# A change to a kernel

A Trainium2 kernel in Tile. Each change is traced through the code before it is run; then its result is given, and at the end why.

## The inputs

From the reference program:

~~~python
D_MODEL = 1024
BATCH = 1
SEQ = 512
DEPTH = 1
MEM_LEN = 256
HEAD_DIM = 64
ATTN_WIDTH = D_MODEL // 2
N_Q_HEADS = ATTN_WIDTH // HEAD_DIM
N_KV_HEADS = N_Q_HEADS // 4
Q_PER_KV = N_Q_HEADS // N_KV_HEADS
WINDOW = 128
BLOCK = 128
CONV_CH = D_MODEL // 4
CONV_WIDTH = 31
MEM_WIDTH = D_MODEL // 4
N_MEM_HEADS = MEM_WIDTH // HEAD_DIM
MIX_WIDTH = ATTN_WIDTH + CONV_CH + MEM_WIDTH
ROPE_THETA = 500000.0
ROPE_DIM = HEAD_DIM // 4
D_FF = 256 * math.ceil(8 * D_MODEL / 3 / 256)
EPS = 1e-6
Q_COLS = N_Q_HEADS * HEAD_DIM
KV_COLS = N_KV_HEADS * HEAD_DIM
GLU_COLS = 2 * CONV_CH
MQ_COLS = N_MEM_HEADS * HEAD_DIM
IN_COLS = Q_COLS + 2 * KV_COLS + GLU_COLS + MQ_COLS
SPLITS = [Q_COLS, Q_COLS + KV_COLS, Q_COLS + 2 * KV_COLS, Q_COLS + 2 * KV_COLS + GLU_COLS]
kernel_name = "hymba_conformer_swa_sink_memory_layer"
_drawn_inputs = setup_inputs
def setup_inputs(seed: int = 0) -> dict:
    key = jax.random.key(seed)
    ks = jax.random.split(key, 32)
    f32 = jnp.float32
    def w(k, shape, fan_in):
        return jax.random.normal(k, shape, f32) * (fan_in ** -0.5)
    def gain(k, shape):
        return 1.0 + 0.05 * jax.random.normal(k, shape, f32)
    L = DEPTH
    start = jax.random.randint(ks[2], (BATCH, 1), 0, 1024, dtype=jnp.int32)
    positions = start + jnp.arange(SEQ, dtype=jnp.int32)[None, :]
    return {
        "x": jax.random.normal(ks[0], (BATCH, SEQ, D_MODEL), f32),
        "mem": jax.random.normal(ks[1], (BATCH, MEM_LEN, D_MODEL), f32),
        "positions": positions,
        "g_ffn1": gain(ks[3], (L, D_MODEL)),
        "w_ffn1_gate": w(ks[4], (L, D_MODEL, D_FF), D_MODEL),
        "w_ffn1_up": w(ks[5], (L, D_MODEL, D_FF), D_MODEL),
        "w_ffn1_down": w(ks[6], (L, D_FF, D_MODEL), D_FF),
        "g_mix": gain(ks[7], (L, D_MODEL)),
        "w_in": w(ks[8], (L, D_MODEL, IN_COLS), D_MODEL),
        "g_q": gain(ks[9], (L, HEAD_DIM)),
        "g_k": gain(ks[10], (L, HEAD_DIM)),
        "sinks": 0.5 * jax.random.normal(ks[11], (L, N_Q_HEADS), f32),
        "w_dw": w(ks[12], (L, CONV_WIDTH, CONV_CH), CONV_WIDTH),
        "b_dw": 0.02 * jax.random.normal(ks[13], (L, CONV_CH), f32),
        "g_conv_ln": gain(ks[14], (L, CONV_CH)),
        "b_conv_ln": 0.02 * jax.random.normal(ks[15], (L, CONV_CH), f32),
        "g_mem": gain(ks[16], (L, D_MODEL)),
        "w_mem_kv": w(ks[17], (L, D_MODEL, 2 * MQ_COLS), D_MODEL),
        "g_mq": gain(ks[18], (L, HEAD_DIM)),
        "g_mk": gain(ks[19], (L, HEAD_DIM)),
        "w_out": w(ks[20], (L, MIX_WIDTH, D_MODEL), MIX_WIDTH),
        "g_ffn2": gain(ks[21], (L, D_MODEL)),
        "w_ffn2_gate": w(ks[22], (L, D_MODEL, D_FF), D_MODEL),
        "w_ffn2_up": w(ks[23], (L, D_MODEL, D_FF), D_MODEL),
        "w_ffn2_down": w(ks[24], (L, D_FF, D_MODEL), D_FF),
    }
def setup_inputs(seed=0):
    import zlib
    import numpy as np
    out = dict(_drawn_inputs(seed))
    spreads = {}
    factors = {'g_ffn1': 2.764,
     'g_mix': 3.065,
     'g_q': 8.0,
     'g_k': 8.0,
     'sinks': 200.0,
     'b_dw': 19.486,
     'g_conv_ln': 15.702,
     'b_conv_ln': 41.492,
     'g_mem': 8.0,
     'g_mq': 8.0,
     'g_mk': 8.0,
     'g_ffn2': 2.888}
    for name, (base, spread) in spreads.items():
        noise = np.random.default_rng([zlib.crc32(name.encode()), seed]).standard_normal(out[name].shape)
        drawn = base * np.exp(spread * noise) if base else spread * noise
        out[name] = __import__('jax').numpy.asarray(drawn.astype(out[name].dtype))
    for name, factor in factors.items():
        out[name] = (out[name] * factor).astype(out[name].dtype)
    return out
~~~

## The kernel

This version passes the check below.

~~~python
import math
from contextlib import ExitStack
import numpy as np
import concourse.bass as bass
import concourse.tile as tile
from concourse import mybir
F32 = mybir.dt.float32
F32R = mybir.dt.float32r
BF16 = mybir.dt.bfloat16
I32 = mybir.dt.int32
AF = mybir.ActivationFunctionType
ALU = mybir.AluOpType
AX = mybir.AxisListType
P = 128
T = 512
KT = 8
NF = 22
NB = 4
ML = 256
HD = 64
EPS = 1e-6
TAPS = 31
QSCALE = HD ** -0.5
C_G1, C_GM, C_G2, C_GMEM = 0, 8, 16, 24
C_GQ, C_GK, C_GMQ, C_GMK = 32, 33, 34, 35
C_BDW, C_GLN, C_BLN = 36, 38, 40
C_WDW = 42
C_SINK = C_WDW + 2 * TAPS
C_INVF = C_SINK + 8
C_N = C_INVF + 1
STARTS = [[0], [1], [2, 3], [4, 5], [6, 7]]
N_WARM = 11
PUMPS = [2, 4, 1, 2, 2, 2, 2, 2, 2, 2, 2, 2, 3, 2, 31]
ON_DVE = [(0, 1), (0, 1), (0,), (), (0, 1, 2, 3), (0,)]
DOWN_CUTS = [(0, 8), (8, 16), (16, 22)]
class Weights:
    def __init__(self, nc, pool, chunks, dma_ahead, conv_ahead, bufs):
        self.nc, self.pool, self.chunks = nc, pool, chunks
        self.dma_ahead, self.conv_ahead, self.bufs = dma_ahead, conv_ahead, bufs
        self.raw, self.split, self.piece = {}, {}, {}
        self.by_hand = 2
        self.loaded = self.done = self.at = 0
    def load_to(self, n):
        while self.loaded < min(n, len(self.chunks)):
            i = self.loaded
            ap = self.chunks[i]
            cols = ap.shape[1]
            raw = self.pool.tile([P, 1024], F32, tag="wraw", name=f"wraw{i}", bufs=self.bufs[0])
            self.raw[i] = (raw, cols)
            if i >= self.by_hand:
                self.nc.sync.dma_start(raw[:, :cols], ap)
            self.loaded += 1
    def split_to(self, n):
        nc = self.nc
        while self.done < min(n, len(self.chunks)):
            i = self.done
            self.load_to(i + 1)
            raw, cols = self.raw.pop(i)
            hi = self.pool.tile([P, 1024], F32R, tag="whi", name=f"whi{i}", bufs=self.bufs[1])
            lo = self.pool.tile([P, 1024], F32R, tag="wlo", name=f"wlo{i}", bufs=self.bufs[2])
            if i < self.by_hand:
                self.piece[i] = (raw, hi, lo)
            else:
                nc.scalar.copy(hi[:, :cols], raw[:, :cols])
                nc.vector.tensor_tensor(lo[:, :cols], raw[:, :cols], hi[:, :cols].bitcast(F32), op=ALU.subtract)
            self.split[i] = (hi, lo, cols)
            self.done += 1
            if i >= self.by_hand:
                self.load_to(i + 1 + self.dma_ahead)
    def load_piece(self, i, c):
        self.nc.sync.dma_start(self.piece[i][0][:, c], self.chunks[i][:, c])
    def split_piece(self, i, c):
        raw, hi, lo = self.piece[i]
        self.nc.scalar.copy(hi[:, c], raw[:, c])
        self.nc.vector.tensor_tensor(lo[:, c], raw[:, c], hi[:, c].bitcast(F32), op=ALU.subtract)
    def next(self):
        i = self.at
        self.at += 1
        self.split_to(i + 1 + self.conv_ahead)
        hi, lo, cols = self.split.pop(i)
        return hi, lo
def layer(tc, ctx, a):
    nc = tc.nc
    PE, ACT, DVE, POOL = nc.tensor, nc.scalar, nc.vector, nc.gpsimd
    keep = ctx.enter_context(tc.tile_pool(name="keep", bufs=1))
    wpool = ctx.enter_context(tc.tile_pool(name="wpool", bufs=1))
    tmp = ctx.enter_context(tc.tile_pool(name="tmp", bufs=1))
    psum = ctx.enter_context(tc.tile_pool(name="psum", bufs=1, space=bass.MemoryType.PSUM))
    uid = [0]
    def nm(s):
        uid[0] += 1
        return f"{s}_{uid[0]}"
    def mm_bank():
        return psum.tile([P, T], F32, tag="mm", name=nm("mm"), bufs=4)
    def sc_bank():
        return psum.tile([P, T], F32, tag="sc", name=nm("sc"), bufs=2)
    def tp_bank():
        return psum.tile([P, T], F32, tag="tp", name=nm("tp"), bufs=2)
    def work():
        return tmp.tile([P, T], F32, tag="t", name=nm("t"), bufs=5)
    def small(n):
        return tmp.tile([P, n], F32, tag=f"s{n}", name=nm("s"), bufs=6)
    chunks = []
    wgu1 = a["wgu1"]
    wgu2 = a["wgu2"]
    def gu(w, f, j):
        return w[f, j].rearrange("p k m -> p (k m)")
    for f in range(NF):
        for j in range(2):
            chunks.append(gu(wgu1, f, j))
        if f == 7:
            for t in range(2):
                chunks.append(a["wmk"][t].rearrange("p k m -> p (k m)"))
            for c in range(2):
                chunks.append(a["wmv"][:, 4 * c : 4 * c + 4].rearrange("p k m -> p (k m)"))
    for d in range(KT):
        for lo, hi in DOWN_CUTS:
            chunks.append(a["wd1"][d, :, lo:hi].rearrange("p k m -> p (k m)"))
    for t in range(12):
        chunks.append(a["win"][t].rearrange("p k m -> p (k m)"))
    for d in range(6):
        chunks.append(a["wout_a"][d].rearrange("p k m -> p (k m)"))
    for n, lo, hi in (("b", 0, 4), ("b", 4, 6), ("c", 0, 4), ("c", 4, 8)):
        chunks.append(a["wout_" + n][:, lo:hi].rearrange("p d k m -> p (d k m)"))
    for d in range(6, KT):
        chunks.append(a["wout_z"][d - 6].rearrange("p k m -> p (k m)"))
    for f in range(NF):
        for j in range(2):
            chunks.append(gu(wgu2, f, j))
    for d in range(KT):
        for lo, hi in DOWN_CUTS:
            chunks.append(a["wd2"][d, :, lo:hi].rearrange("p k m -> p (k m)"))
    W = Weights(nc, wpool, chunks, dma_ahead=3, conv_ahead=1, bufs=(4, 3, 3))
    par = keep.tile([P, C_N], F32, name="par")
    ident = keep.tile([P, P], F32, name="ident")
    x = keep.tile([P, KT, T], F32, name="x")
    xh = keep.tile([P, KT, T], F32R, name="xh")
    xl = keep.tile([P, KT, T], F32R, name="xl")
    nc.scalar.dma_start(par, a["par"])
    warm = tmp.tile([P, T], BF16, tag="t", name="warm", bufs=5)
    DVE.memset(warm, 0.0)
    wact = small(4)
    DVE.memset(wact, 0.0)
    ACT.activation(wact, wact, AF.Silu)
    wps = tp_bank()
    for i in range(N_WARM):
        PE.matmul(wps, warm[:, :P], warm, start=True, stop=True)
    W.split_to(2)
    for ks in STARTS:
        nc.sync.dma_start(x[:, ks[0] : ks[-1] + 1], a["xT"][:, ks[0] : ks[-1] + 1])
        for i in range(2):
            W.load_piece(i, slice(ks[0] * P, (ks[-1] + 1) * P))
    W.load_to(4)
    nc.scalar.dma_start(ident, a["ident"])
    posi = keep.tile([P, T], I32, name="posi")
    ones = keep.tile([P, 1], F32, name="ones")
    DVE.memset(ones, 1.0)
    pair = keep.tile([P, 2], F32, name="pair")
    DVE.memset(pair, 0.0)
    DVE.memset(pair[0:64, 0:1], 1.0)
    DVE.memset(pair[64:128, 1:2], 1.0)
    avg = keep.tile([P, P], F32, name="avg")
    DVE.memset(avg, 1.0 / 256.0)
    rb = keep.tile([P, T], F32, name="rb")
    rtok = keep.tile([P, NB], F32, name="rtok")
    rtok2 = keep.tile([P, NB], F32, name="rtok2")
    def rsqrt(out, v, shape):
        n = int(np.prod(shape[1:]))
        h = small(n)[:, :n]
        yy = small(n)[:, :n]
        if len(shape) == 3:
            h = h.rearrange("p (a b) -> p a b", b=shape[2])
            yy = yy.rearrange("p (a b) -> p a b", b=shape[2])
        DVE.tensor_scalar(out.bitcast(I32), v.bitcast(I32), -0.5, float(0x5F3759DF), op0=ALU.mult, op1=ALU.add)
        DVE.tensor_scalar(h, v, -0.5, None, op0=ALU.mult)
        for _ in range(3):
            DVE.tensor_tensor(yy, out, out, op=ALU.mult)
            DVE.tensor_tensor(yy, yy, h, op=ALU.mult)
            DVE.scalar_tensor_tensor(out, yy, 1.5, out, op0=ALU.add, op1=ALU.mult)
    def mm3(ps, wh, wl, ks, hi, lo, first, last, woff=0):
        for i, k in enumerate(ks):
            w = slice((k - woff) * P, (k - woff + 1) * P)
            PE.matmul(ps, wh[:, w], hi(k), start=first and i == 0, stop=False)
            PE.matmul(ps, wh[:, w], lo(k), start=False, stop=False)
            PE.matmul(ps, wl[:, w], hi(k), start=False, stop=last and i == len(ks) - 1)
    xhk = lambda k: xh[:, k]
    xlk = lambda k: xl[:, k]
    def scaled_split(d, gcol):
        g = par[:, gcol + d : gcol + d + 1]
        ACT.activation(xh[:, d], x[:, d], AF.Identity, scale=g)
        DVE.scalar_tensor_tensor(xl[:, d], x[:, d], g, xh[:, d].bitcast(F32), op0=ALU.mult, op1=ALU.subtract)
    class Norm:
        def __init__(self):
            self.sum = None
        def add(self, d, on_pool=False):
            sq = work() if d else tmp.tile([P, T], F32, tag="sqsum", name=nm("sqsum"), bufs=1)
            if on_pool:
                POOL.tensor_tensor(sq, x[:, d], x[:, d], op=ALU.mult)
            else:
                ACT.activation(sq, x[:, d], AF.Square)
            if d == 0:
                self.sum = sq
            elif d < KT - 1:
                POOL.tensor_tensor(self.sum, self.sum, sq, op=ALU.add)
            else:
                DVE.tensor_tensor(self.sum, self.sum, sq, op=ALU.add)
        def stats(self):
            self.ps = tp_bank()
            for b in range(NB):
                PE.matmul(self.ps[:, b : b + 1], self.sum[:, b * P : (b + 1) * P], ones, start=True, stop=True)
            v = small(NB)
            DVE.tensor_scalar(v, self.ps[:, :NB], 1.0 / 1024.0, EPS, op0=ALU.mult, op1=ALU.add)
            rsqrt(rtok, v, (P, NB))
            self.bc = work()
            DVE.tensor_copy(
                self.bc.rearrange("p (b m) -> p b m", b=NB), rtok.unsqueeze(2).to_broadcast([P, NB, P])
            )
        def spread(self):
            ps = tp_bank()
            for b in range(NB):
                s = slice(b * P, (b + 1) * P)
                PE.transpose(ps[:, s], self.bc[:, s], ident)
            DVE.tensor_copy(rb, ps)
    def ffn(hpool, norm, first, late, hooks, next_gain, last):
        h_hi = [None] * NF
        h_lo = [None] * NF
        def evac(f, g, u):
            t1 = work()
            DVE.tensor_tensor(t1, g, rb, op=ALU.mult)
            ACT.activation(t1, t1, AF.Silu)
            t2 = work()
            DVE.tensor_tensor(t2, u, t1, op=ALU.mult)
            h_hi[f] = hpool.tile([P, T], F32R, tag="h", name=nm("hh"), bufs=2 * NF)
            h_lo[f] = hpool.tile([P, T], F32R, tag="h", name=nm("hl"), bufs=2 * NF)
            ACT.copy(h_hi[f], t2)
            DVE.tensor_tensor(h_lo[f], t2, h_hi[f].bitcast(F32), op=ALU.subtract)
        held = None
        for f in range(NF):
            g, u = (sc_bank(), sc_bank()) if f % 3 == 2 else (mm_bank(), mm_bank())
            gh, gl = W.next()
            if f == 0:
                uh, ul = W.next()
                for ks in first:
                    mm3(g, gh, gl, ks, xhk, xlk, ks[0] == 0, ks[-1] == 7)
                    mm3(u, uh, ul, ks, xhk, xlk, ks[0] == 0, ks[-1] == 7)
                if not late:
                    norm.stats()
                held = (g, u)
                continue
            mm3(g, gh, gl, range(8), xhk, xlk, True, True)
            if f == 1:
                if late:
                    norm.stats()
                else:
                    norm.spread()
                    evac(0, *held)
            uh, ul = W.next()
            mm3(u, uh, ul, range(8), xhk, xlk, True, True)
            if f == 1 and late:
                norm.spread()
                evac(0, *held)
            evac(f, g, u)
            for hook in hooks.get(f, ()):
                hook()
        nxt = Norm()
        for d in range(KT):
            cuts = [W.next() for _ in DOWN_CUTS] if last and d == KT - 1 else None
            for t0, t1 in [(0, T)] if cuts is None else [(0, T // 2), (T // 2, T)]:
                ps = mm_bank()[:, : t1 - t0]
                for c, (lo, hi) in enumerate(DOWN_CUTS):
                    wh, wl = W.next() if cuts is None else cuts[c]
                    mm3(
                        ps, wh, wl, range(lo, hi), lambda k: h_hi[k][:, t0:t1], lambda k: h_lo[k][:, t0:t1],
                        lo == 0, hi == NF, woff=lo,
                    )
                o = work()[:, : t1 - t0]
                xd = x[:, d, t0:t1]
                DVE.scalar_tensor_tensor(o, ps, 0.5, rb[:, t0:t1], op0=ALU.mult, op1=ALU.mult)
                if not last:
                    DVE.tensor_tensor(xd, o, xd, op=ALU.add)
                    nxt.add(d)
                    scaled_split(d, next_gain)
                else:
                    DVE.tensor_tensor(o, o, xd, op=ALU.add)
                    nc.sync.dma_start(a["out"][d, :, t0:t1], o)
        return nxt
    norm = Norm()
    for ks in STARTS:
        scaled_split(ks[0], C_G1)
        for i in range(2):
            W.split_piece(i, slice(ks[0] * P, (ks[-1] + 1) * P))
        for k in ks[1:]:
            scaled_split(k, C_G1)
    W.split_to(3)
    for k in range(KT):
        norm.add(k, on_pool=k < 4)
    mk = keep.tile([P, 2, ML], F32, name="mk")
    mv = keep.tile([P, 2, ML], F32, name="mv")
    cosb = keep.tile([P, T], F32, name="cosb")
    sinb = keep.tile([P, T], F32, name="sinb")
    maskb = keep.tile([P, 2, T], BF16, name="maskb")
    identb = keep.tile([P, P], BF16, name="identb")
    nsink = keep.tile([P, 8], F32, name="nsink")
    def memory(hpool):
        st = {}
        def part0():
            mh, ml, raws = [], [], []
            for c in range(2):
                raw = wpool.tile([P, 1024], F32, tag="wraw", name=nm("mraw"), bufs=4)
                nc.scalar.dma_start(raw, a["memT"][:, 4 * c : 4 * c + 4].rearrange("p k m -> p (k m)"))
                raws.append(raw)
            st.update(mh=mh, ml=ml, raws=raws)
        def piece(c):
                mh, ml = st["mh"], st["ml"]
                raw = st["raws"][c // 2]
                hi = hpool.tile([P, T], F32R, tag="h", name=nm("mh"), bufs=2 * NF)
                lo = hpool.tile([P, T], F32R, tag="h", name=nm("ml"), bufs=2 * NF)
                sq = work()
                r0 = (c % 2) * T
                ACT.activation(sq, raw[:, r0 : r0 + T], AF.Square)
                for j in range(2):
                    k = 2 * c + j
                    g = par[:, C_GMEM + k : C_GMEM + k + 1]
                    r = raw[:, r0 + j * ML : r0 + (j + 1) * ML]
                    s = slice(j * ML, (j + 1) * ML)
                    ACT.activation(hi[:, s], r, AF.Identity, scale=g)
                    DVE.scalar_tensor_tensor(lo[:, s], r, g, hi[:, s].bitcast(F32), op0=ALU.mult, op1=ALU.subtract)
                mh.append(hi)
                ml.append(lo)
                if c == 0:
                    st["tot"] = keep.tile([P, T], F32, name="mtot")
                    POOL.tensor_copy(st["tot"], sq)
                else:
                    POOL.tensor_tensor(st["tot"], st["tot"], sq, op=ALU.add)
        def sums():
            tot = st["tot"]
            ssum = tp_bank()
            for b in range(2):
                for j in range(2):
                    PE.matmul(ssum[:, b : b + 1], tot[:, j * ML + b * P : j * ML + (b + 1) * P], ones, start=j == 0, stop=j == 1)
            v = small(2)
            DVE.tensor_scalar(v, ssum[:, :2], 1.0 / 1024.0, EPS, op0=ALU.mult, op1=ALU.add)
            rm = keep.tile([P, 2], F32, name="rm")
            rsqrt(rm, v, (P, 2))
            st.update(rm=rm)
        def part1():
            mh, ml, rm = st["mh"], st["ml"], st["rm"]
            hk = lambda k: mh[k // 2][:, (k % 2) * ML : (k % 2 + 1) * ML]
            lk = lambda k: ml[k // 2][:, (k % 2) * ML : (k % 2 + 1) * ML]
            kps = mm_bank()
            stat = tp_bank()
            for t in range(2):
                wh, wl = W.next()
                mm3(kps[:, t * ML : (t + 1) * ML], wh, wl, range(8), hk, lk, True, True)
            sq = work()
            ACT.activation(sq, kps, AF.Square)
            ACT.activation(mk.rearrange("p t m -> p (t m)"), kps, AF.Identity, scale=par[:, C_GMK : C_GMK + 1])
            vps = mm_bank()
            for c in range(2):
                wh, wl = W.next()
                st[f"v{c}"] = (wh, wl)
            for b in range(2):
                o = vps[:, b * ML : (b + 1) * ML]
                for c in range(2):
                    wh, wl = st[f"v{c}"]
                    for j in range(4):
                        k = 4 * c + j
                        s = slice(b * P, (b + 1) * P)
                        w = slice(j * ML, (j + 1) * ML)
                        PE.matmul(o, hk(k)[:, s], wh[:, w], start=k == 0, stop=False)
                        PE.matmul(o, lk(k)[:, s], wh[:, w], start=False, stop=False)
                        PE.matmul(o, hk(k)[:, s], wl[:, w], start=False, stop=k == 7)
            for b in range(2):
                DVE.tensor_scalar(mv[:, b], vps[:, b * ML : (b + 1) * ML], rm[:, b : b + 1], None, op0=ALU.mult)
            for t in range(2):
                for b in range(2):
                    c = (t * 2 + b) * 2
                    PE.matmul(stat[:, c : c + 2], sq[:, t * ML + b * P : t * ML + (b + 1) * P], pair, start=True, stop=True)
            v = small(8)
            rm2 = small(2)
            DVE.tensor_tensor(rm2, rm, rm, op=ALU.mult)
            v3 = v.rearrange("p (t bh) -> p t bh", t=2)
            for b in range(2):
                vb = v.rearrange("p (t b h) -> p t b h", t=2, b=2)[:, :, b]
                sb = stat[:, :8].rearrange("p (t b h) -> p t b h", t=2, b=2)[:, :, b]
                DVE.tensor_scalar(vb, sb, rm2[:, b : b + 1], 1.0 / HD, op0=ALU.mult, op1=ALU.mult)
            DVE.tensor_scalar(v, v, EPS, None, op0=ALU.add)
            f = small(8)
            rsqrt(f, v, (P, 8))
            for b in range(2):
                fb = f.rearrange("p (t b h) -> p t b h", t=2, b=2)[:, :, b]
                DVE.tensor_scalar(fb, fb, rm[:, b : b + 1], None, op0=ALU.mult)
            bc = work()
            DVE.tensor_copy(bc.rearrange("p (c m) -> p c m", c=8), f.unsqueeze(2).to_broadcast([P, 8, HD]))
            st["bc"] = bc
        def part2():
            ps = tp_bank()
            for i in range(4):
                s = slice(i * P, (i + 1) * P)
                PE.transpose(ps[:, s], st["bc"][:, s], ident)
            m = mk.rearrange("p t m -> p (t m)")
            DVE.tensor_tensor(m, m, ps, op=ALU.mult)
        return part0, piece, sums, part1, part2
    maskf = keep.tile([P, 256], F32, name="maskf")
    def late_inputs():
        nc.scalar.dma_start(posi, a["pos"])
        nc.scalar.dma_start(maskf[:, :256], a["mask"])
    def rotary():
        MAGIC = 12582912.0
        TWO_PI = 2.0 * math.pi
        A1, A2 = 6.25, 17.0 / 512.0
        rest = TWO_PI - A1 - A2
        q = 2.0 ** -22
        A3 = round(rest / q) * q
        A4 = rest - A3
        B1 = 6.28125
        rest = TWO_PI - B1
        q = 2.0 ** -21
        B2 = round(rest / q) * q
        B3 = rest - B2
        ang, k1, u, k2 = work(), work(), work(), work()
        DVE.tensor_copy(ang, posi)
        DVE.tensor_scalar(ang, ang, par[:, C_INVF : C_INVF + 1], None, op0=ALU.mult)
        DVE.tensor_scalar(k1, ang, 1.0 / (TWO_PI * 4096.0), MAGIC, op0=ALU.mult, op1=ALU.add)
        DVE.tensor_scalar(k1, k1, MAGIC, 4096.0, op0=ALU.subtract, op1=ALU.mult)
        for c in (A1, A2, A3):
            DVE.scalar_tensor_tensor(ang, k1, -c, ang, op0=ALU.mult, op1=ALU.add)
        DVE.scalar_tensor_tensor(u, k1, -A4, ang, op0=ALU.mult, op1=ALU.add)
        DVE.tensor_scalar(k2, u, 1.0 / TWO_PI, MAGIC, op0=ALU.mult, op1=ALU.add)
        DVE.tensor_scalar(k2, k2, MAGIC, None, op0=ALU.subtract)
        for c in (B1, B2, B3):
            DVE.scalar_tensor_tensor(ang, k2, -c, ang, op0=ALU.mult, op1=ALU.add)
        DVE.scalar_tensor_tensor(ang, k1, -A4, ang, op0=ALU.mult, op1=ALU.add)
        DVE.tensor_scalar(ang, ang, 3.1415925, -3.1415925, op0=ALU.min, op1=ALU.max)
        ACT.activation(sinb, ang, AF.Sin)
        ACT.activation(k1, ang, AF.Abs)
        DVE.tensor_scalar(k1, k1, -1.0, math.pi / 2, op0=ALU.mult, op1=ALU.add)
        ACT.activation(cosb, k1, AF.Sin)
    def consts():
        pc = maskf[:, :256]
        DVE.tensor_copy(maskb[:, :, 0:256], pc.unsqueeze(1).to_broadcast([P, 2, 256]))
        DVE.tensor_copy(maskb[:, :, 256:512], pc.unsqueeze(1).to_broadcast([P, 2, 256]))
        DVE.memset(maskb[:, 0, 0:128], -1e30)
        DVE.tensor_copy(identb, ident)
        DVE.tensor_scalar(nsink, par[:, C_SINK : C_SINK + 8], -1.0, None, op0=ALU.mult)
    with tc.tile_pool(name="h1", bufs=1) as hpool:
        p0, piece, sums, p1, p2 = memory(hpool)
        hooks = {1: [p0, late_inputs], 6: [sums], 7: [p1], 8: [p2], 10: [rotary], 11: [consts]}
        for c in range(4):
            hooks.setdefault(2 + c, []).append(lambda c=c: piece(c))
        norm = ffn(hpool, norm, STARTS, True, hooks, C_GM, False)
    with tc.tile_pool(name="mix", bufs=1) as mix:
        if True:
            norm = mixing(tc, nc, a, mix, W, norm, locals())
    with tc.tile_pool(name="h2", bufs=1) as hpool:
        ffn(hpool, norm, [[0, 1, 2, 3, 4, 5, 6], [7]], False, {}, None, True)
def mixing(tc, nc, a, mix, W, norm, e):
    PE, ACT, DVE, POOL = nc.tensor, nc.scalar, nc.vector, nc.gpsimd
    mm_bank, sc_bank, tp_bank, work, small = (e[n] for n in ("mm_bank", "sc_bank", "tp_bank", "work", "small"))
    par, ident, x, rb, rtok, rtok2 = (e[n] for n in ("par", "ident", "x", "rb", "rtok", "rtok2"))
    ones, pair, avg, mk, mv, cosb, sinb = (e[n] for n in ("ones", "pair", "avg", "mk", "mv", "cosb", "sinb"))
    maskb, identb, nsink = (e[n] for n in ("maskb", "identb", "nsink"))
    mm3, xhk, xlk, rsqrt, nm = (e[n] for n in ("mm3", "xhk", "xlk", "rsqrt", "nm"))
    scaled_split, Norm = e["scaled_split"], e["Norm"]
    yh = mix.tile([P, KT, T], F32R, name="yh")
    yl = mix.tile([P, KT, T], F32R, name="yl")
    pad = mix.tile([P, 2, T + 32], F32, name="pad")
    conv = mix.tile([P, 2, T], F32, name="conv")
    kT = mix.tile([P, T], F32, name="kT")
    vtok = mix.tile([P, NB, P], F32, name="vtok")
    for i in range(2):
        POOL.memset(pad[:, i, 0:30], 0.0)
    def qtile():
        return mix.tile([P, T], F32, tag="q", name=nm("q"), bufs=4)
    def ptile():
        return mix.tile([P, 2, ML], F32, tag="p", name=nm("p"), bufs=8)
    def pttile():
        return mix.tile([P, T], F32, tag="pt", name=nm("pt"), bufs=8)
    def proj():
        wh, wl = W.next()
        ps = mm_bank()
        mm3(ps, wh, wl, range(8), xhk, xlk, True, True)
        return ps
    def glu(i, ps_a, ps_g):
        t = work()
        DVE.tensor_tensor(t, ps_g, rb, op=ALU.mult)
        ACT.activation(t, t, AF.Sigmoid)
        t2 = work()
        DVE.tensor_tensor(t2, ps_a, rb, op=ALU.mult)
        DVE.tensor_tensor(pad[:, i, 30 : 30 + T], t2, t, op=ALU.mult)
    def taps():
        w = lambda i, j: par[:, C_WDW + i * TAPS + j : C_WDW + i * TAPS + j + 1]
        for i in range(2):
            DVE.tensor_scalar(
                conv[:, i], pad[:, i, 0:T], w(i, 0), par[:, C_BDW + i : C_BDW + i + 1], op0=ALU.mult, op1=ALU.add
            )
        yield
        for j in range(1, TAPS):
            for i in range(2):
                DVE.scalar_tensor_tensor(conv[:, i], pad[:, i, j : j + T], w(i, j), conv[:, i], op0=ALU.mult, op1=ALU.add)
            yield
    tap = taps()
    def pump(n):
        for _ in range(n):
            next(tap, None)
    def head_stats(ps, raw, gcol):
        sq = work()
        ACT.activation(sq, ps, AF.Square)
        ACT.activation(raw, ps, AF.Identity, scale=par[:, gcol : gcol + 1])
        return sq
    def head_sums(sqs):
        st = tp_bank()
        for t, sq in enumerate(sqs):
            for b in range(NB):
                c = (t * NB + b) * 2
                PE.matmul(st[:, c : c + 2], sq[:, b * P : (b + 1) * P], pair, start=True, stop=True)
        return st
    def head_factor(st, n, out, scale):
        m = n * NB * 2
        v = small(m)
        sh = "p (t b h) -> p t b h"
        r2 = rtok2.unsqueeze(2).to_broadcast([P, NB, 2])
        r1 = rtok.unsqueeze(2).to_broadcast([P, NB, 2])
        for t in range(n):
            c = slice(t * NB * 2, (t + 1) * NB * 2)
            DVE.tensor_tensor(
                v[:, c].rearrange("p (b h) -> p b h", h=2), st[:, c].rearrange("p (b h) -> p b h", h=2), r2, op=ALU.mult
            )
        DVE.tensor_scalar(v, v, 1.0 / HD, EPS, op0=ALU.mult, op1=ALU.add)
        rsqrt(out, v, (P, m))
        for t in range(n):
            c = slice(t * NB * 2, (t + 1) * NB * 2)
            o = out[:, c].rearrange("p (b h) -> p b h", h=2)
            DVE.scalar_tensor_tensor(o, o, scale, r1, op0=ALU.mult, op1=ALU.mult)
    def rope(q):
        s = work()
        u = work()
        DVE.stream_shuffle(s, q, list(range(8, 16)) + list(range(0, 8)) + list(range(16, 32)))
        POOL.tensor_tensor(s, s, sinb, op=ALU.mult)
        DVE.tensor_tensor(u, q, cosb, op=ALU.mult)
        DVE.tensor_tensor(q, u, s, op=ALU.add)
    class Attend:
        def __init__(self, q, fac, nfac, kt, vt, windowed, t):
            self.q, self.fac, self.nfac, self.kt, self.vt, self.win, self.t = q, fac, nfac, kt, vt, windowed, t
            self.p, self.pt, self.banks = {}, {}, {}
            self.den = mix.tile([P, NB * 2], F32, tag="den", name=nm("den"), bufs=3)
            self.neg = mix.tile([P, NB * 2], F32, tag="neg", name=nm("neg"), bufs=3)
        def cols(self, n):
            return slice(P, 2 * P) if self.win and n == 0 else slice(0, 2 * P)
        def scores(self, j):
            self.banks[j] = banks = [sc_bank(), sc_bank()] if j == 0 else [mm_bank(), mm_bank()]
            if self.win:
                for h in range(2):
                    PE.matmul(banks[h], identb, maskb[:, j], start=True, stop=False, skip_group_check=True)
            for i in range(2):
                n = 2 * j + i
                c = self.cols(n)
                for h in range(2):
                    rows = slice(h * HD, (h + 1) * HD)
                    ks = slice((n - 1) * P + c.start, (n - 1) * P + c.stop) if self.win else slice(0, ML)
                    PE.matmul(
                        banks[h][:, i * ML + c.start : i * ML + c.stop], self.q[rows, n * P : (n + 1) * P],
                        self.kt[rows, ks], start=not self.win, stop=True, skip_group_check=True,
                    )
        def soft(self, j):
            mx = small(4)
            hj = lambda t: t.rearrange("p (n h) -> p h n", h=2)[:, :, 2 * j : 2 * j + 2]
            for h in range(2):
                DVE.tensor_reduce(
                    mx[:, 2 * h : 2 * h + 2], self.banks[j][h].rearrange("p (n k) -> p n k", n=2), axis=AX.X, op=ALU.max
                )
            neg = hj(self.neg)
            DVE.tensor_tensor(neg, mx.rearrange("p (h n) -> p h n", h=2), hj(self.nfac), op=ALU.mult)
            if self.win:
                sink = nsink[:, 2 * self.t : 2 * self.t + 2].unsqueeze(2).to_broadcast([P, 2, 2])
                DVE.tensor_tensor(neg, neg, sink, op=ALU.min)
            for h in range(2):
                ps = self.banks[j][h].rearrange("p (n k) -> p n k", n=2)
                p = ptile()
                for i in range(2):
                    n = 2 * j + i
                    c = self.cols(n)
                    m = n * 2 + h
                    ACT.activation(
                        p[:, i, c], ps[:, i, c], AF.Exp, scale=self.fac[:, m : m + 1], bias=self.neg[:, m : m + 1],
                        accum_out=self.den[:, m : m + 1],
                    )
                    self.p[n, h] = p[:, i]
        def weights(self):
            if self.win:
                es = small(8)
                DVE.tensor_tensor(
                    es.rearrange("p (n h) -> p n h", h=2), self.neg.rearrange("p (n h) -> p n h", h=2),
                    nsink[:, 2 * self.t : 2 * self.t + 2].unsqueeze(1).to_broadcast([P, NB, 2]), op=ALU.subtract,
                )
                ACT.activation(es, es, AF.Exp)
                DVE.tensor_tensor(self.den, self.den, es, op=ALU.add)
            DVE.reciprocal(self.den, self.den)
            for h in range(2):
                for n in range(NB):
                    c = self.cols(n)
                    i = n * 2 + h
                    if 2 * h + n // 2 in ON_DVE[self.win * 2 + self.t]:
                        DVE.tensor_scalar(self.p[n, h][:, c], self.p[n, h][:, c], self.den[:, i : i + 1], None, op0=ALU.mult)
                    else:
                        ACT.activation(self.p[n, h][:, c], self.p[n, h][:, c], AF.Copy, scale=self.den[:, i : i + 1])
        def turn(self, h):
            if self.win:
                slots = [(0, 0), (1, 0), (1, 1), (2, 1), (2, 2), (3, 2), (3, 3)]
                groups = [slots[:4], slots[4:]]
            else:
                groups = [[(n, b) for n in range(NB)] for b in range(2)]
            for g in groups:
                ps = tp_bank()
                for i, (n, b) in enumerate(g):
                    c = (b - n + 1) * P if self.win else b * P
                    PE.transpose(ps[:, i * P : (i + 1) * P], self.p[n, h][:, c : c + P], ident)
                s = pttile()
                w = len(g) * P
                ACT.copy(s[:, :w], ps[:, :w])
                for i, (n, b) in enumerate(g):
                    self.pt[h, n, b] = (s, i)
        def values(self, yt):
            ps = tp_bank()
            if self.win:
                for n in range(NB):
                    for b in ([n - 1, n] if n else [0]):
                        for h in range(2):
                            s, i = self.pt[h, n, b]
                            PE.matmul(
                                ps[h * HD : (h + 1) * HD, n * P : (n + 1) * P], self.vt[:, b, h * HD : (h + 1) * HD],
                                s[:, i * P : (i + 1) * P], start=b == max(n - 1, 0), stop=b == n, skip_group_check=True,
                            )
            else:
                for b in range(2):
                    for h in range(2):
                        hh = (2 * self.t + h) * HD
                        s, _ = self.pt[h, 0, b]
                        PE.matmul(
                            ps[h * HD : (h + 1) * HD, :], self.vt[:, b, hh : hh + HD], s,
                            start=b == 0, stop=b == 1, skip_group_check=True,
                        )
            put_y(yt, ps)
    def put_y(i, src):
        ACT.copy(yh[:, i], src)
        DVE.tensor_tensor(yl[:, i], src, yh[:, i].bitcast(F32), op=ALU.subtract)
    h_a, h_g = W.next(), W.next()
    ps_a, ps_g = mm_bank(), mm_bank()
    mm3(ps_a, *h_a, range(7), xhk, xlk, True, False)
    mm3(ps_g, *h_g, range(7), xhk, xlk, True, False)
    mm3(ps_a, *h_a, [7], xhk, xlk, False, True)
    mm3(ps_g, *h_g, [7], xhk, xlk, False, True)
    norm.stats()
    DVE.tensor_tensor(rtok2, rtok, rtok, op=ALU.mult)
    ps_a1 = proj()
    norm.spread()
    glu(0, ps_a, ps_g)
    ps_g1 = proj()
    glu(1, ps_a1, ps_g1)
    def query(gcol):
        ps = proj()
        qt = qtile()
        return head_stats(ps, qt, gcol), qt
    def factors(st, n):
        f = mix.tile([P, 8 * n], F32, tag="qfac", name=nm("qfac"), bufs=3)
        nf = mix.tile([P, 8 * n], F32, tag="qnfac", name=nm("qnfac"), bufs=3)
        head_factor(st, n, f, QSCALE)
        DVE.tensor_scalar(nf, f, -1.0, None, op0=ALU.mult)
        return [(f[:, 8 * i : 8 * i + 8], nf[:, 8 * i : 8 * i + 8]) for i in range(n)]
    sq_m0, m0 = query(C_GMQ)
    pump(PUMPS[0])
    sq_m1, m1 = query(C_GMQ)
    st = head_sums([sq_m0, sq_m1])
    pump(PUMPS[1])
    (f0, n0), (f1, n1) = factors(st, 2)
    M0 = Attend(m0, f0, n0, mk[:, 0], mv, False, 0)
    M1 = Attend(m1, f1, n1, mk[:, 1], mv, False, 1)
    ps = proj()
    k_sq = head_stats(ps, kT, C_GK)
    M0.scores(0)
    M0.scores(1)
    pump(PUMPS[2])
    M0.soft(0)
    M0.soft(1)
    kst = head_sums([k_sq])
    pump(PUMPS[3])
    M0.weights()
    kfac = mix.tile([P, 8], F32, name="kfac")
    head_factor(kst, 1, kfac, 1.0)
    kbc = work()
    DVE.tensor_copy(kbc.rearrange("p (c m) -> p c m", c=8), kfac.unsqueeze(2).to_broadcast([P, 8, HD]))
    ps = proj()
    vraw = work()
    ACT.copy(vraw, ps)
    M1.scores(0)
    M0.turn(0)
    M1.scores(1)
    M0.turn(1)
    pump(PUMPS[4])
    M1.soft(0)
    M1.soft(1)
    pump(PUMPS[5])
    M1.weights()
    sq0, q0 = query(C_GQ)
    M0.values(0)
    ps = tp_bank()
    for b in range(NB):
        s = slice(b * P, (b + 1) * P)
        PE.transpose(ps[:, s], kbc[:, s], ident)
    DVE.tensor_tensor(kT, kT, ps, op=ALU.mult)
    ps = tp_bank()
    for b in range(NB):
        s = slice(b * P, (b + 1) * P)
        PE.transpose(ps[:, s], vraw[:, s], ident)
    DVE.tensor_tensor(
        vtok, ps.rearrange("p (b m) -> p b m", b=NB), rtok.unsqueeze(2).to_broadcast([P, NB, P]), op=ALU.mult
    )
    rope(kT)
    M1.turn(0)
    M1.turn(1)
    rope(q0)
    sq1, q1 = query(C_GQ)
    M1.values(1)
    st = head_sums([sq0, sq1])
    rope(q1)
    pump(PUMPS[6])
    (f0, n0), (f1, n1) = factors(st, 2)
    S0 = Attend(q0, f0, n0, kT, vtok, True, 0)
    S1 = Attend(q1, f1, n1, kT, vtok, True, 1)
    sq2, q2 = query(C_GQ)
    S0.scores(0)
    S0.scores(1)
    pump(PUMPS[7])
    S0.soft(0)
    S0.soft(1)
    rope(q2)
    S0.weights()
    pump(PUMPS[8])
    sq3, q3 = query(C_GQ)
    S1.scores(0)
    S0.turn(0)
    S1.scores(1)
    S0.turn(1)
    st = head_sums([sq2, sq3])
    pump(PUMPS[9])
    S1.soft(0)
    S1.soft(1)
    rope(q3)
    S1.weights()
    (f0, n0), (f1, n1) = factors(st, 2)
    S2 = Attend(q2, f0, n0, kT, vtok, True, 2)
    S3 = Attend(q3, f1, n1, kT, vtok, True, 3)
    yhk = lambda k: yh[:, k]
    ylk = lambda k: yl[:, k]
    nxt = Norm()
    wa, banks = {}, {}
    def out_a(d, ks):
        if d not in wa:
            wa[d] = W.next()
            banks[d] = mm_bank() if d < 4 else sc_bank()
        mm3(banks[d], *wa[d], ks, yhk, ylk, ks[0] == 0, False)
    def finish(d):
        DVE.tensor_tensor(x[:, d], banks[d], x[:, d], op=ALU.add)
        nxt.add(d)
        scaled_split(d, C_G2)
    out_a(0, [0, 1])
    out_a(1, [0, 1])
    S0.values(2)
    S2.scores(0)
    S1.turn(0)
    S2.scores(1)
    S1.turn(1)
    pump(PUMPS[10])
    S2.soft(0)
    S2.soft(1)
    pump(PUMPS[11])
    S2.weights()
    out_a(0, [2])
    out_a(1, [2])
    S1.values(3)
    S3.scores(0)
    S2.turn(0)
    S3.scores(1)
    S2.turn(1)
    pump(PUMPS[12])
    S3.soft(0)
    S3.soft(1)
    pump(PUMPS[13])
    S3.weights()
    out_a(0, [3])
    out_a(1, [3])
    S2.values(4)
    pump(PUMPS[14])
    out_a(2, [0, 1, 2, 3])
    out_a(3, [0, 1, 2, 3])
    mean = tp_bank()
    for i in range(2):
        PE.matmul(mean, avg, conv[:, i], start=i == 0, stop=i == 1)
    for i in range(2):
        DVE.tensor_tensor(conv[:, i], conv[:, i], mean, op=ALU.subtract)
    S3.turn(0)
    S3.turn(1)
    csq = []
    for i in range(2):
        s = work()
        ACT.activation(s, conv[:, i], AF.Square)
        csq.append(s)
    out_a(4, [0, 1, 2, 3])
    S3.values(5)
    vs = tp_bank()
    for b in range(NB):
        for i in range(2):
            PE.matmul(vs[:, b : b + 1], csq[i][:, b * P : (b + 1) * P], ones, start=i == 0, stop=i == 1)
    v = small(NB)
    DVE.tensor_scalar(v, vs[:, :NB], 1.0 / 256.0, EPS, op0=ALU.mult, op1=ALU.add)
    r = small(NB)
    rsqrt(r, v, (P, NB))
    bc = work()
    DVE.tensor_copy(bc.rearrange("p (b m) -> p b m", b=NB), r.unsqueeze(2).to_broadcast([P, NB, P]))
    out_a(5, [0, 1, 2, 3])
    wb = [W.next(), W.next()]
    ps = tp_bank()
    for b in range(NB):
        s = slice(b * P, (b + 1) * P)
        PE.transpose(ps[:, s], bc[:, s], ident)
    for i in range(2):
        DVE.tensor_tensor(conv[:, i], conv[:, i], ps, op=ALU.mult)
        ACT.activation(
            conv[:, i], conv[:, i], AF.Silu, scale=par[:, C_GLN + i : C_GLN + i + 1], bias=par[:, C_BLN + i : C_BLN + i + 1]
        )
        put_y(6 + i, conv[:, i])
    for d in range(6):
        mm3(banks[d], *wb[d // 4], [4, 5], yhk, ylk, False, False, woff=4 - 2 * (d % 4))
    wc = [W.next(), W.next()]
    for d in range(6):
        mm3(banks[d], *wc[d // 4], [6, 7], yhk, ylk, False, True, woff=6 - 2 * (d % 4))
        finish(d)
    for d in range(6, KT):
        banks[d] = mm_bank()
        mm3(banks[d], *W.next(), range(6), yhk, ylk, True, False)
        mm3(banks[d], *wc[1], [6, 7], yhk, ylk, False, True, woff=6 - 2 * (d % 4))
        finish(d)
    return nxt
def _gate_up(g, u):
    return np.ascontiguousarray(
        np.stack([w[0].reshape(KT, P, NF, P).transpose(2, 1, 0, 3) for w in (g, u)], axis=1)
    )
def _columns(w):
    k, n = w.shape
    return np.ascontiguousarray(w.reshape(k // P, P, n // P, P).transpose(2, 1, 0, 3))
def _head_pairs(w):
    return w.reshape(w.shape[0], 2, 4, HD).transpose(0, 2, 1, 3).reshape(w.shape[0], 512)
def _layout(i):
    i = {k: np.asarray(v) for k, v in i.items()}
    out = {}
    out["xT"] = np.ascontiguousarray(i["x"][0].T.reshape(KT, P, T).transpose(1, 0, 2))
    out["memT"] = np.ascontiguousarray(i["mem"][0].T.reshape(KT, P, ML).transpose(1, 0, 2))
    out["pos"] = np.ascontiguousarray(np.broadcast_to(i["positions"][0][None, :], (P, T)))
    out["wgu1"] = _gate_up(i["w_ffn1_gate"], i["w_ffn1_up"])
    out["wgu2"] = _gate_up(i["w_ffn2_gate"], i["w_ffn2_up"])
    out["wd1"] = _columns(i["w_ffn1_down"][0])
    out["wd2"] = _columns(i["w_ffn2_down"][0])
    w = i["w_in"][0]
    q, k, v, u, mq = np.split(w, [512, 640, 768, 1280], axis=1)
    q = _head_pairs(q)
    cols = [u[:, 0:128], u[:, 256:384], u[:, 128:256], u[:, 384:512], mq, k, v, q]
    out["win"] = _columns(np.concatenate(cols, axis=1))
    w = i["w_mem_kv"][0]
    out["wmk"] = _columns(w[:, :256])
    out["wmv"] = np.ascontiguousarray(w[:, 256:].reshape(KT, P, 256).transpose(1, 0, 2))
    w = i["w_out"][0]
    r = np.concatenate([w[768:], _head_pairs(w[:512].T).T, w[512:768]], axis=0)
    two = lambda m: np.ascontiguousarray(m.reshape(2, P, KT, P).transpose(1, 2, 0, 3))
    out["wout_a"] = _columns(r[:512, :768])
    out["wout_b"] = two(r[512:768])
    out["wout_c"] = two(r[768:])
    out["wout_z"] = _columns(r[:768, 768:])
    par = np.zeros((P, C_N), np.float32)
    for c, n in ((C_G1, "g_ffn1"), (C_GM, "g_mix"), (C_G2, "g_ffn2"), (C_GMEM, "g_mem")):
        par[:, c : c + KT] = i[n][0].reshape(KT, P).T
    for c, n in ((C_GQ, "g_q"), (C_GK, "g_k"), (C_GMQ, "g_mq"), (C_GMK, "g_mk")):
        par[:, c] = np.tile(i[n][0], 2)
    for c, n in ((C_BDW, "b_dw"), (C_GLN, "g_conv_ln"), (C_BLN, "b_conv_ln")):
        par[:, c : c + 2] = i[n][0].reshape(2, P).T
    wd = i["w_dw"][0]
    for t in range(2):
        par[:, C_WDW + t * TAPS : C_WDW + (t + 1) * TAPS] = wd[:, t * P : (t + 1) * P].T
    sinks = i["sinks"][0].reshape(2, 4).T.reshape(8)
    par[:, C_SINK : C_SINK + 8] = sinks[None, :]
    freq = (500000.0 ** (-np.arange(8) / 8)).astype(np.float32)
    d = np.arange(P) % HD
    par[:, C_INVF] = np.where(d < 8, -freq[d % 8], np.where(d < 16, freq[d % 8], np.float32(0)))
    out["par"] = par
    out["ident"] = np.eye(P, dtype=np.float32)
    rel = (np.arange(P)[:, None] + P) - np.arange(2 * P)[None, :]
    out["mask"] = np.where((rel >= 0) & (rel < P), np.float32(0), np.float32(-1e30))
    return out
def kernel(**inputs):
    import concourse.bacc as _bacc
    from concourse.bass_utils import run_bass_kernel_spmd as _run
    nc = _bacc.Bacc("TRN2", target_bir_lowering=False, num_devices=1)
    arrays, a = {}, {}
    for name, v in _layout(inputs).items():
        arrays[f"in_{name}"] = v
        a[name] = nc.dram_tensor(f"in_{name}", v.shape, mybir.dt.from_np(v.dtype), kind="ExternalInput").ap()
    a["out"] = nc.dram_tensor("out_0", (KT, P, T), F32, kind="ExternalOutput").ap()
    with tile.TileContext(nc) as tc, ExitStack() as ctx:
        layer(tc, ctx, a)
    r = _run(nc, [arrays], core_ids=[0])
    got = r.results[0]["out_0"]
    return np.ascontiguousarray(got.reshape(KT * P, T).T)[None]
~~~

## The check

Each version is built for the chip and then run in the instruction-level simulator with its race detector on. The run must end, and the outputs must be finite and agree with the reference within bounds. A version can fail by a data race, a semaphore race, a deadlock, NaN or inf, wrong values, a read of memory that it has not written, or a refusal by the build. The simulator fills memory that was never written with NaN and refuses most reads of bytes that still belong to an earlier tile. Tile gives a tile its slot at its first write; tiles of one tag take their slots in the order in which the code first writes them, while other ready work may be reordered; a deadlock over slots is found when the kernel is built.

## Change 1, to the kernel above

~~~diff
--- before.py
+++ after.py
@@ -152,7 +152,6 @@
             W.load_piece(i, slice(ks[0] * P, (ks[-1] + 1) * P))
     W.load_to(4)
     nc.scalar.dma_start(ident, a["ident"])
-    posi = keep.tile([P, T], I32, name="posi")
     ones = keep.tile([P, 1], F32, name="ones")
     DVE.memset(ones, 1.0)
     pair = keep.tile([P, 2], F32, name="pair")
@@ -294,7 +293,8 @@
     W.split_to(3)
     for k in range(KT):
         norm.add(k, on_pool=k < 4)
-    mk = keep.tile([P, 2, ML], F32, name="mk")
+    mkh = keep.tile([P, T], F32R, name="mkh")
+    mkl = keep.tile([P, T], F32R, name="mkl")
     mv = keep.tile([P, 2, ML], F32, name="mv")
     cosb = keep.tile([P, T], F32, name="cosb")
     sinb = keep.tile([P, T], F32, name="sinb")
@@ -328,7 +328,7 @@
                 mh.append(hi)
                 ml.append(lo)
                 if c == 0:
-                    st["tot"] = keep.tile([P, T], F32, name="mtot")
+                    st["tot"] = hpool.tile([P, T], F32, tag="h", name="mtot", bufs=2 * NF)
                     POOL.tensor_copy(st["tot"], sq)
                 else:
                     POOL.tensor_tensor(st["tot"], st["tot"], sq, op=ALU.add)
@@ -354,7 +354,8 @@
                 mm3(kps[:, t * ML : (t + 1) * ML], wh, wl, range(8), hk, lk, True, True)
             sq = work()
             ACT.activation(sq, kps, AF.Square)
-            ACT.activation(mk.rearrange("p t m -> p (t m)"), kps, AF.Identity, scale=par[:, C_GMK : C_GMK + 1])
+            st["mk"] = work()
+            ACT.activation(st["mk"], kps, AF.Identity, scale=par[:, C_GMK : C_GMK + 1])
             vps = mm_bank()
             for c in range(2):
                 wh, wl = W.next()
@@ -398,11 +399,15 @@
             for i in range(4):
                 s = slice(i * P, (i + 1) * P)
                 PE.transpose(ps[:, s], st["bc"][:, s], ident)
-            m = mk.rearrange("p t m -> p (t m)")
-            DVE.tensor_tensor(m, m, ps, op=ALU.mult)
+            raw = work()
+            DVE.tensor_tensor(raw, st["mk"], ps, op=ALU.mult)
+            ACT.copy(mkh, raw)
+            DVE.tensor_tensor(mkl, raw, mkh.bitcast(F32), op=ALU.subtract)
         return part0, piece, sums, part1, part2
-    maskf = keep.tile([P, 256], F32, name="maskf")
-    def late_inputs():
+    late = {}
+    def late_inputs(hpool):
+        late["pos"] = posi = hpool.tile([P, T], I32, tag="h", name="posi", bufs=2 * NF)
+        late["mask"] = maskf = hpool.tile([P, T], F32, tag="h", name="maskf", bufs=2 * NF)
         nc.scalar.dma_start(posi, a["pos"])
         nc.scalar.dma_start(maskf[:, :256], a["mask"])
     def rotary():
@@ -419,7 +424,7 @@
         B2 = round(rest / q) * q
         B3 = rest - B2
         ang, k1, u, k2 = work(), work(), work(), work()
-        DVE.tensor_copy(ang, posi)
+        DVE.tensor_copy(ang, late["pos"])
         DVE.tensor_scalar(ang, ang, par[:, C_INVF : C_INVF + 1], None, op0=ALU.mult)
         DVE.tensor_scalar(k1, ang, 1.0 / (TWO_PI * 4096.0), MAGIC, op0=ALU.mult, op1=ALU.add)
         DVE.tensor_scalar(k1, k1, MAGIC, 4096.0, op0=ALU.subtract, op1=ALU.mult)
@@ -437,7 +442,7 @@
         DVE.tensor_scalar(k1, k1, -1.0, math.pi / 2, op0=ALU.mult, op1=ALU.add)
         ACT.activation(cosb, k1, AF.Sin)
     def consts():
-        pc = maskf[:, :256]
+        pc = late["mask"][:, :256]
         DVE.tensor_copy(maskb[:, :, 0:256], pc.unsqueeze(1).to_broadcast([P, 2, 256]))
         DVE.tensor_copy(maskb[:, :, 256:512], pc.unsqueeze(1).to_broadcast([P, 2, 256]))
         DVE.memset(maskb[:, 0, 0:128], -1e30)
@@ -445,7 +450,7 @@
         DVE.tensor_scalar(nsink, par[:, C_SINK : C_SINK + 8], -1.0, None, op0=ALU.mult)
     with tc.tile_pool(name="h1", bufs=1) as hpool:
         p0, piece, sums, p1, p2 = memory(hpool)
-        hooks = {1: [p0, late_inputs], 6: [sums], 7: [p1], 8: [p2], 10: [rotary], 11: [consts]}
+        hooks = {1: [p0, lambda: late_inputs(hpool)], 6: [sums], 7: [p1], 8: [p2], 10: [rotary], 11: [consts]}
         for c in range(4):
             hooks.setdefault(2 + c, []).append(lambda c=c: piece(c))
         norm = ffn(hpool, norm, STARTS, True, hooks, C_GM, False)
@@ -458,7 +463,9 @@
     PE, ACT, DVE, POOL = nc.tensor, nc.scalar, nc.vector, nc.gpsimd
     mm_bank, sc_bank, tp_bank, work, small = (e[n] for n in ("mm_bank", "sc_bank", "tp_bank", "work", "small"))
     par, ident, x, rb, rtok, rtok2 = (e[n] for n in ("par", "ident", "x", "rb", "rtok", "rtok2"))
-    ones, pair, avg, mk, mv, cosb, sinb = (e[n] for n in ("ones", "pair", "avg", "mk", "mv", "cosb", "sinb"))
+    ones, pair, avg, mkh, mkl, mv, cosb, sinb = (
+        e[n] for n in ("ones", "pair", "avg", "mkh", "mkl", "mv", "cosb", "sinb")
+    )
     maskb, identb, nsink = (e[n] for n in ("maskb", "identb", "nsink"))
     mm3, xhk, xlk, rsqrt, nm = (e[n] for n in ("mm3", "xhk", "xlk", "rsqrt", "nm"))
     scaled_split, Norm = e["scaled_split"], e["Norm"]
@@ -471,7 +478,7 @@
     for i in range(2):
         POOL.memset(pad[:, i, 0:30], 0.0)
     def qtile():
-        return mix.tile([P, T], F32, tag="q", name=nm("q"), bufs=4)
+        return mix.tile([P, T], F32, tag="q", name=nm("q"), bufs=3)
     def ptile():
         return mix.tile([P, 2, ML], F32, tag="p", name=nm("p"), bufs=8)
     def pttile():
@@ -558,10 +565,15 @@
                 for h in range(2):
                     rows = slice(h * HD, (h + 1) * HD)
                     ks = slice((n - 1) * P + c.start, (n - 1) * P + c.stop) if self.win else slice(0, ML)
-                    PE.matmul(
-                        banks[h][:, i * ML + c.start : i * ML + c.stop], self.q[rows, n * P : (n + 1) * P],
-                        self.kt[rows, ks], start=not self.win, stop=True, skip_group_check=True,
-                    )
+                    o = banks[h][:, i * ML + c.start : i * ML + c.stop]
+                    qs = slice(n * P, (n + 1) * P)
+                    if self.win:
+                        PE.matmul(o, self.q[rows, qs], self.kt[rows, ks], start=False, stop=True, skip_group_check=True)
+                    else:
+                        (qh, ql), (kh, kl) = self.q, self.kt
+                        PE.matmul(o, qh[rows, qs], kh[rows, ks], start=True, stop=False, skip_group_check=True)
+                        PE.matmul(o, ql[rows, qs], kh[rows, ks], start=False, stop=False, skip_group_check=True)
+                        PE.matmul(o, qh[rows, qs], kl[rows, ks], start=False, stop=True, skip_group_check=True)
         def soft(self, j):
             mx = small(4)
             hj = lambda t: t.rearrange("p (n h) -> p h n", h=2)[:, :, 2 * j : 2 * j + 2]
@@ -667,14 +679,24 @@
         head_factor(st, n, f, QSCALE)
         DVE.tensor_scalar(nf, f, -1.0, None, op0=ALU.mult)
         return [(f[:, 8 * i : 8 * i + 8], nf[:, 8 * i : 8 * i + 8]) for i in range(n)]
-    sq_m0, m0 = query(C_GMQ)
+    def mem_query():
+        ps = proj()
+        sq = work()
+        ACT.activation(sq, ps, AF.Square)
+        g = par[:, C_GMQ : C_GMQ + 1]
+        hi = mix.tile([P, T], F32R, tag="mq", name=nm("mqh"), bufs=4)
+        lo = mix.tile([P, T], F32R, tag="mq", name=nm("mql"), bufs=4)
+        ACT.activation(hi, ps, AF.Identity, scale=g)
+        DVE.scalar_tensor_tensor(lo, ps, g, hi.bitcast(F32), op0=ALU.mult, op1=ALU.subtract)
+        return sq, (hi, lo)
+    sq_m0, m0 = mem_query()
     pump(PUMPS[0])
-    sq_m1, m1 = query(C_GMQ)
+    sq_m1, m1 = mem_query()
     st = head_sums([sq_m0, sq_m1])
     pump(PUMPS[1])
     (f0, n0), (f1, n1) = factors(st, 2)
-    M0 = Attend(m0, f0, n0, mk[:, 0], mv, False, 0)
-    M1 = Attend(m1, f1, n1, mk[:, 1], mv, False, 1)
+    M0 = Attend(m0, f0, n0, (mkh[:, 0 * ML : 1 * ML], mkl[:, 0 * ML : 1 * ML]), mv, False, 0)
+    M1 = Attend(m1, f1, n1, (mkh[:, 1 * ML : 2 * ML], mkl[:, 1 * ML : 2 * ML]), mv, False, 1)
     ps = proj()
     k_sq = head_stats(ps, kT, C_GK)
     M0.scores(0)
~~~

### Trace

**Step 1. The hunks in order.**
- `posi`, `mtot`, `maskf` leave pool `keep`; they become tiles of tag `h` (44 slots of 2048 B) in `h1`.
- `mk` in `keep` is replaced by `mkh` and `mkl`, F32R, `[P, T]`.
- `part1` puts the scaled keys in `st["mk"] = work()`; `part2` multiplies into `raw = work()` and splits into `mkh`, `mkl`.
- `late_inputs(hpool)` takes a pool; `rotary` and `consts` read `late[...]`.
- `mixing` fetches `mkh`, `mkl` from `e`.
- Tag `q` goes from 4 to 3 slots; a new tag `mq` has 4.
- `scores` issues three F32R matmuls in the non-windowed case.
- `mem_query` replaces `query(C_GMQ)`; M0 and M1 take pairs.

**Step 2. Do the `h` slots suffice?** First writes run: f=0 and f=1 give 4 tiles (`evac(0)` sits in f=1), then `posi` and `maskf` make 6. At f=2, `evac` gives 2, `piece(0)` gives `mh`, `ml` and `mtot`: 11. At f=3, 4, 5, four each: 23. At f=6, 7, 8, two each: 29. f=15 brings 43, and f=16 asks for tiles 44 and 45. Tile 45 needs a release. `mtot` was last read in `sums` (f=6), the eight memory tiles in `part1` (f=7), `posi` by `DVE.tensor_copy(ang, late["pos"])` (f=10), `maskf` in `consts` (f=11). Eleven tiles are free for the 11 excess of 55 over 44. None of those readers waits for an h tile of f=16 or later, so there is no cycle.

**Step 3. Who writes these three tiles?** `nc.scalar.dma_start(posi, a["pos"])` fills all 512 int32 columns. The mask DMA fills 256 columns of a 512-column tile, and `pc = late["mask"][:, :256]` reads exactly those. `POOL.tensor_copy(st["tot"], sq)` fills `mtot` at c=0 before the adds. GpSimd touches SBUF only. The hook order 1, 10, 11 puts the dictionary entries before their use. The lambda reads `hpool` while it is still `h1`.

**Step 4. Does `work()` with five slots lock up?** Around f=7 the order is t1(7), t2(7), `sq`, `st["mk"]`, `bc`, then t1(8), t2(8), `raw`. `sq` is released by the `stat` matmuls, which precede `bc` by data. At t1(8) the long-lived ones are `mk` and `bc`; with t1 and t2 that makes four, and `raw` can take the fifth. The transposes in `part2` end `bc`, the multiply ends `st["mk"]`, and the subtract ends `raw`. `rotary` takes four at f=10, when none of these is held. Even if evac(9)'s tiles are still live, their readers do not depend on `rotary`. No cycle forms.

**Step 5. Space, in bytes per partition, small tiles rounded to 32.**
- `keep`: par 480, ident 512, x/xh/xl 49152, ones and pair 64, avg 512, rb 2048, rtok and rtok2 64, mkh/mkl 4096, mv 2048, cosb/sinb 4096, maskb 2048, identb 256, nsink and rm 64. Sum 65440.
- `wpool`: 16384 + 12288 + 12288 = 40960.
- `tmp`: t 10240, s2/s4/s8 576, s16 384, sqsum 2048. Sum 13248.

The base is 119648. With `h1` or `h2` at 90112 the total is 209760.

`mix`: yh/yl 32768, pad 4352, conv 4096, kT and vtok 4096, q 6144, p 16384, pt 16384, den and neg 192, qfac and qnfac 384, kfac 32, mq 8192. Sum 93024, so the mixing phase stands at 212672.

The Trainium skill's SBUF page gives about 208 KiB usable, which is 212992. That leaves at most 320 B. As a cross-check, the earlier layout had `keep` at 68512 and its h phase at 212832, and that version built. The new peak is 160 B below a total already accepted.

**Step 6. Is `q` with three slots enough?** Only q0, q1, q2, q3 remain in the tag. `sq3, q3 = query(C_GQ)` needs q0's slot. q0's last readers are the matmuls of `S0.scores(0)` and `S0.scores(1)`, written earlier and independent of q3. `rope(q0)` comes before them. The slot frees. `mq` has four tiles for four slots, so no wait exists there.

**Step 7. Operands of `mem_query`.** `ACT.activation(hi, ps, AF.Identity, scale=g)` reads PSUM and writes SBUF. `DVE.scalar_tensor_tensor(lo, ps, g, hi.bitcast(F32), ...)` has a single PSUM tensor; `g` and `hi` lie in SBUF from partition 0. The PSUM page's limit of one PSUM tensor input for VectorE is met. The same holds for `DVE.tensor_tensor(raw, st["mk"], ps)`. ScalarE and VectorE both read the projection bank; Tile serialises two engines on one bank. `sq` is taken before `hi`, as `head_stats` did, so the count of work tiles in mixing is unchanged.

**Step 8. Are the score groups sound?** For j=0, i=0, h=0: `o` is `banks[0][:, 0:256]`, stationary `qh[0:64, 0:128]`, moving `kh[0:64, 0:256]`; start, middle, stop. Then h=1 goes to `banks[1]` with rows 64 to 127. At i=1, `start=True` on columns 256:512 clears the written bits of the whole bank, while the group of columns 0:256 already had its third matmul. Could the clear land between them? The three are consecutive writes to one tile in program order, and the page has matmuls complete in order. The last trip, n=3, reads `q[rows, 384:512]`, inside the tile. Each bank receives one row tile only, since h selects both, so the row-tile collision is not reached. Both operands are F32R, each written as F32R by its producer. The Trainium skill does not say anything against F32R on 64 rows.

**Step 9. Is the arithmetic equal?** `qh·kh + ql·kh + qh·kl` drops only `ql·kl`, the form `mm3` uses for the projections. With gains of 8 on both sides the logits have a spread near 64, so a relative error near the product of two split residues gives a small absolute shift. `mkh` holds the keys after the factor and `part2` covers all 512 columns; `[0:256]` serves t=0 and `[256:512]` t=1, matching `mk[:, 0]` and `mk[:, 1]`. The factors and `soft` are unchanged.

**Step 10. Names.** `mkh` and `mkl` are locals of `layer` and reach `e` through `locals()`. No reader of the old `mk`, `posi` or outer `maskf` remains. Inside `scores`, `self.win` is false for M0 and M1 only, so the tuples are unpacked only there; no other method reads `self.q` or `self.kt`.

**Step 11. Weighing.** No fault was found. The narrowest place is space, closed by the sum 212672 against 212832 in the passing layout. The riskiest new access is the F32R matmul over 64 rows, `PE.matmul(o, qh[rows, qs], kh[rows, ks], start=True, stop=False, ...)`, closed by `banks[h]` keeping one row tile per bank and by F32R producers. The forecast is a pass, with the leftover doubt on a builder rule for that form and on the precision of the scores.

Verdict before the run: it passes the check (chance of passing: 87 in 100).

### Result

The version passed the check.

## Why change 1 passed

A near version was refused by the build:

~~~text
ValueError: Not enough space for pool "h1" with 88 kb per partition, max_allocated=0 in MemoryType.SB. There was 86 kb per partition left
  Pool allocated at kernel.py:450
  line 928, in kernel: with tile.TileContext(nc) as tc, ExitStack() as ctx:
~~~

From that version to this one:

~~~diff
--- before.py
+++ after.py
@@ -153,5 +153,4 @@
     W.load_to(4)
     nc.scalar.dma_start(ident, a["ident"])
-    posi = keep.tile([P, T], I32, name="posi")
     ones = keep.tile([P, 1], F32, name="ones")
     DVE.memset(ones, 1.0)
@@ -330,5 +329,5 @@
                 ml.append(lo)
                 if c == 0:
-                    st["tot"] = keep.tile([P, T], F32, name="mtot")
+                    st["tot"] = hpool.tile([P, T], F32, tag="h", name="mtot", bufs=2 * NF)
                     POOL.tensor_copy(st["tot"], sq)
                 else:
@@ -406,6 +405,8 @@
             DVE.tensor_tensor(mkl, raw, mkh.bitcast(F32), op=ALU.subtract)
         return part0, piece, sums, part1, part2
-    maskf = keep.tile([P, 256], F32, name="maskf")
-    def late_inputs():
+    late = {}
+    def late_inputs(hpool):
+        late["pos"] = posi = hpool.tile([P, T], I32, tag="h", name="posi", bufs=2 * NF)
+        late["mask"] = maskf = hpool.tile([P, T], F32, tag="h", name="maskf", bufs=2 * NF)
         nc.scalar.dma_start(posi, a["pos"])
         nc.scalar.dma_start(maskf[:, :256], a["mask"])
@@ -424,5 +425,5 @@
         B3 = rest - B2
         ang, k1, u, k2 = work(), work(), work(), work()
-        DVE.tensor_copy(ang, posi)
+        DVE.tensor_copy(ang, late["pos"])
         DVE.tensor_scalar(ang, ang, par[:, C_INVF : C_INVF + 1], None, op0=ALU.mult)
         DVE.tensor_scalar(k1, ang, 1.0 / (TWO_PI * 4096.0), MAGIC, op0=ALU.mult, op1=ALU.add)
@@ -442,5 +443,5 @@
         ACT.activation(cosb, k1, AF.Sin)
     def consts():
-        pc = maskf[:, :256]
+        pc = late["mask"][:, :256]
         DVE.tensor_copy(maskb[:, :, 0:256], pc.unsqueeze(1).to_broadcast([P, 2, 256]))
         DVE.tensor_copy(maskb[:, :, 256:512], pc.unsqueeze(1).to_broadcast([P, 2, 256]))
@@ -450,5 +451,5 @@
     with tc.tile_pool(name="h1", bufs=1) as hpool:
         p0, piece, sums, p1, p2 = memory(hpool)
-        hooks = {1: [p0, late_inputs], 6: [sums], 7: [p1], 8: [p2], 10: [rotary], 11: [consts]}
+        hooks = {1: [p0, lambda: late_inputs(hpool)], 6: [sums], 7: [p1], 8: [p2], 10: [rotary], 11: [consts]}
         for c in range(4):
             hooks.setdefault(2 + c, []).append(lambda c=c: piece(c))
~~~

The tight place is SBUF space. With 44 slots of 2048 B, pool `h1` needs 90112 B, the message's "88 kb". `mkh` and `mkl` replace `mk` and put 2048 B more into `keep`. The passing kernel already stood at 212832 B in this phase, against 212992 B (the SBUF page's roughly 208 KiB).

The near version kept `posi` (2048), `mtot` (2048) and `maskf` (1024) in `keep`. By recount `keep` is then 70560 B; with `wpool` 40960 and `tmp` 13248 that is 124768, leaving about 88,000 B, the message's "86 kb". The request exceeds it by about 2,000 B.

Here those three are tiles of tag `h`, as in `st["tot"] = hpool.tile([P, T], F32, tag="h", name="mtot", bufs=2 * NF)`. `keep` falls to 65440 B and the phase totals 209760. They add no slots, because `bufs=2 * NF` stays. The tag now sees 55 tiles over 44 slots. The 11 extra ones can reuse the slots of eight memory tiles, `mtot`, `posi` and `maskf`, whose last readers run by f=11, while tile 45 is first written at f=16.

The mixing phase is the new peak: 119648 + 93024 = 212672 B, just under the limit of about 208 KiB, helped by `bufs=3` on tag `q`. The deciding rule is that the open pools must fit together in a partition; it comes from the message, and the size from the skill page.

The trace in hindsight. The forecast was right. Step 5 decided it, with step 2 showing that the slots are reused without a cycle. Recounted: `keep` 65440, base 119648, `mix` 93024, peak 212672, earlier h phase 212832; 55 tiles over 44 slots. The near version's "86 kb" left agrees with step 5's sums and limit to within 1 KiB, which is too coarse to confirm the rounding to 32 B. The pass settles, for the build and the simulator, step 11's doubts about F32R matmuls on 64 rows and about the precision of the scores; a run on a chip is not run. Step 9's size of the dropped term was an estimate.

To carry over. When a split adds a long-lived tile to a nearly full SBUF, sum every phase of open pools in bytes, and for tiles moved into a rotating tag, check that their last readers come before the first write that needs their slots.
